# A change to a kernel

A Trainium2 kernel in raw Bass for eight cores. Each change is traced through the code before it is run; then its result is given, and at the end why.

## The inputs

From the reference program:

~~~python
D_MODEL = 1024
BATCH = 32
SEQ = 2048
DEPTH = 1
CHUNK = 64
EXPAND = 2
E_TOTAL = EXPAND * D_MODEL
E_POOL = E_TOTAL // 2
E_CONV = E_TOTAL // 2
POOL_WINDOWS = (2, 4, 8, 16)
N_POOL_GROUPS = len(POOL_WINDOWS)
POOL_GROUP = E_POOL // N_POOL_GROUPS
CONV_K = 3
N_BRANCHES = 2
RMS_EPS = 1e-6
IN_SPLITS = (E_POOL, E_POOL,
             E_CONV, E_CONV, E_CONV, E_CONV,
             D_MODEL, D_MODEL)
IN_WIDTH = sum(IN_SPLITS)
kernel_name = "hybrid_pool_shortconv_gated_merge_adaln"
def setup_inputs(seed: int = 0) -> dict:
    key = jax.random.key(seed)
    ks = jax.random.split(key, 16)
    f32 = jnp.float32
    nrm = lambda k, shape, sc: jax.random.normal(k, shape, f32) * sc
    return {
        "x": nrm(ks[0], (BATCH, SEQ, D_MODEL), 1.0),
        "c": nrm(ks[1], (BATCH, D_MODEL), 1.0),
        "ada_w": nrm(ks[2], (DEPTH, D_MODEL, 3 * D_MODEL), 0.2 * D_MODEL ** -0.5),
        "ada_b": nrm(ks[3], (DEPTH, 3 * D_MODEL), 0.02),
        "norm_g": 1.0 + nrm(ks[4], (DEPTH, D_MODEL), 0.05),
        "w_in": nrm(ks[5], (DEPTH, D_MODEL, IN_WIDTH), D_MODEL ** -0.5),
        "b_in": nrm(ks[6], (DEPTH, IN_WIDTH), 0.02),
        "pool_w": nrm(ks[7], (DEPTH, N_POOL_GROUPS, POOL_GROUP, POOL_GROUP), POOL_GROUP ** -0.5),
        "pool_scale": 1.0 + nrm(ks[8], (DEPTH, E_POOL), 0.1),
        "conv_w": nrm(ks[9], (DEPTH, CONV_K, E_CONV), CONV_K ** -0.5),
        "conv_b": nrm(ks[10], (DEPTH, E_CONV), 0.02),
        "w_out_a": nrm(ks[11], (DEPTH, E_POOL, D_MODEL), E_POOL ** -0.5),
        "w_out_b": nrm(ks[12], (DEPTH, E_CONV, D_MODEL), E_CONV ** -0.5),
        "w_o": nrm(ks[13], (DEPTH, D_MODEL, D_MODEL), D_MODEL ** -0.5),
        "final_g": 1.0 + nrm(ks[14], (D_MODEL,), 0.05),
    }
~~~

## The kernel

This version passes the check below. Parts that the changes do not touch are left out, as marked.

~~~python
import itertools
import numpy as np
from contextlib import ExitStack
import concourse.bass as bass
import concourse.mybir as mybir
from concourse.bass_utils import run_bass_kernel_spmd
F32 = mybir.dt.float32
BF16 = mybir.dt.bfloat16
F16 = mybir.dt.float16
I32 = mybir.dt.int32
AF = mybir.ActivationFunctionType
ALU = mybir.AluOpType
D = 1024
SEQ = 2048
NCORES = 8
TP = 1024
# ... lines 17 to 20 left out
FP = 2
# ... lines 22 to 25 left out
    def __init__(self, sem, keys, by=1):
        self.sem = sem
        self.by = by
        self.at = {key: (i + 1) * by for i, key in enumerate(keys)}
# ... lines 30 to 56 left out
        for n, (side, g) in enumerate(pool_steps(p)):
# ... lines 58 to 70 left out
    return key[0] in "zo" and not (key[0] == "z" and key[1] == 0 and key[2] < 8)
# ... lines 72 to 80 left out
        self.before = {key: keys[i - size] if i >= size else None for i, key in enumerate(keys)}
    def of(self, s):
        return [key for key in self.keys if self.slot[key] == s]
# ... lines 84 to 90 stand in the diff
    return ("WXY"[r], n)
def set_chunks(name):
    kind, j = name
    return {"A": (2 * j, 2 * j + 1), "B": (8 + 2 * j, 9 + 2 * j), "X": (24 + j, 32 + j),
# ... lines 95 to 101 stand in the diff
    return [weight_of(k) for k in keys if k[1] == 0]
def build_nc(nseq):
    NT = nseq * SEQ
    NPASS = NT // TP
    LAST = NPASS - 1
    order = weight_order()
    place = {w: n for n, w in enumerate(order)}
    rec_of, home = {}, {}
# ... lines 110 to 114 left out
    dt_in = lambda n, sh: nc.dram_tensor(n, sh, F32, kind="ExternalInput").ap()
    x_d = dt_in("x", [NT, D])
    xt_d = dt_in("xT", [8, 128, NT])
# ... lines 118 to 127 left out
    rec_d = nc.dram_tensor("rec", [40, 128, 4096], F16, kind="Internal").ap()
# ... lines 129 to 131 left out
    with ExitStack() as st:
        sbt = lambda n, sh, dt: st.enter_context(nc.sbuf_tensor("sb_" + n, sh, dt))
        pst = lambda n, sh, dt: st.enter_context(nc.psum_tensor("ps_" + n, sh, dt))
        def signal(name, keys, by=1):
            return Signal(st.enter_context(nc.semaphore(name)), keys, by)
        hT = [sbt("hT%d" % i, [128, 8, TP], F16) for i in range(2)]
        ya = sbt("ya", [128, 8, TP], F16)
        yb = sbt("yb", [128, 8, TP], F16)
        mg = sbt("mg", [128, 8, TP], BF16)
# ... lines 141 to 148 left out
        Asc = sbt("Asc", [128, 8, nseq], F32)
# ... lines 150 to 152 left out
        invc = sbt("invc", [128, 16], F32)
# ... lines 154 to 156 left out
        nwt = sbt("nwt", [128, 64], F32)
# ... lines 158 to 161 left out
        XT = sbt("xt", [128, 1024], F32)
        TB = sbt("tb", [128, 1024], F32)
        G = [sbt("g%d" % i, [128, 1024], F32) for i in range(2)]
# ... lines 165 to 167 left out
        V = [sbt("v_%d" % i, [128, TP + 2], F32) for i in range(2)]
# ... lines 169 to 174 left out
        wset_flat = [wreg[:, s * 3584:(s + 1) * 3584] for s in range(4)]
# ... lines 176 to 184 left out
        tst = [sreg[:, i * 2048:(i + 1) * 2048] for i in range(3)]
# ... lines 186 to 192 stand in the diff
        XNB = [rb[:, i * 512:(i + 1) * 512].bitcast(F16) for i in range(2)]
        pw = fgbc[:].bitcast(F16).rearrange("p (g k n) -> p g k n", g=4, k=2)
        wv_t = mg[:].bitcast(F16)
        stage = [XT, TB, T1[0], T1[1], T2[0], T2[1], T3[0], T3[1]]
# ... lines 197 to 220 left out
        def seq_of(p):
            return (p * TP) // SEQ
        def new_seq(p):
            return p > 0 and seq_of(p) != seq_of(p - 1)
        prods = products(FP)
        zr = Ring(prods, NZ, 2)
        stream = [k for k in prods if uses_weights(k)]
# ... lines 228 to 232 left out
        def keeps(n):
            p, w = stream[n][1], weight_of(stream[n])
            return p == 1 if w in late else p == 0
# ... lines 236 to 247 left out
        fast = [(p, i) for p in range(FP, NPASS) for i in range(40)]
        passes = range(FP, NPASS)
# ... lines 250 to 254 left out
        groups = [(p, g) for p in range(NPASS) for side, g in pool_steps(p) if side == "A"]
# ... lines 256 to 258 left out
        plain = [(p, t) for p, t in tiles if p < LAST or t < 6]
# ... lines 260 to 266 stand in the diff
        half_done = signal("half_done", (6, 7))
# ... lines 268 to 281 left out
        p7_done = signal("p7_done", fast)
        p4_done = signal("p4_done", fast)
        p3_done = signal("p3_done", fast)
        o_keys = [(p, side, q) for p in passes for q in range(4) for side in "ab"]
        halves = [(p, t, h) for p in range(FP - 1, LAST) for t in range(8) for h in range(2)]
        half_tail = signal("half_tail", halves)
# ... lines 288 to 290 left out
        c1_read = signal("c1_read", [k for k in fast if SETS[k[1]][0] not in "ab"])
        gate_out = signal("gate_out", [(p, g) for p in passes for g in range(4)])
        sig_out = signal("sig_out", [(p, j) for p in passes for j in range(8)])
        c22_out = signal("c22_out", fast)
        c12_out = signal("c12_out", fast)
        v_out = signal("v_out", convs1)
        b_out = signal("b_out", convs1)
        o_read = signal("o_read", o_keys)
# ... lines 299 to 308 stand in the diff
        cast_a = signal("cast_a", [("w", 0), ("w", 1)] + [(m, 1) for m in range(7)] + [(7, 0), (7, 1)])
        tap2_out = signal("tap2_out", convs)
        h_out = signal("h_out", nexts)
        st_sq = signal("st_sq", nexts)
        y_sq = signal("y_sq", plain)
# ... lines 314 to 327 left out
        wo_out = signal("wo_out", [(b, k) for b in range(nseq) for k in range(8)])
# ... lines 329 to 336 left out
        dma = lambda name, keys: signal("d_" + name, keys, 16)
# ... lines 338 to 346 stand in the diff
            fill_keys[10 + i] = ["adaw"] + [("wo", b, k) for b in range(nseq) for k in range(8) if k % 6 == i]
        fill = [dma("fill%d" % h, fill_keys[h]) for h in range(16)]
# ... lines 349 to 362 left out
        gb_in = dma("gb", range(nseq))
# ... lines 364 to 369 stand in the diff
        stored = [dma("st%d" % i, [k for k in plain if tile_slot(*k) == i]) for i in range(6)]
# ... lines 371 to 393 left out
            return rows_in[tile_slot(p, t)]
# ... lines 395 to 401 stand in the diff
            return fill[7 + made.index(name) % 3](name)
        def sums_at(name):
# ... lines 404 to 411 stand in the diff
            return (Z[2][:, 0:512], Z[2][:, 512:1024], Z[3][:, 0:512])[(i + p - FP + 1) % 3]
        def ago(p, i, n):
            if i >= n:
                return (p, i - n)
            return (p - 1, i + 40 - n) if p > FP else None
# ... lines 417 to 432 left out
        def closing(t, n):
            at = 32 + 12 * (t - 6) + n
# ... lines 435 to 459 left out
        def tensor(e):
# ... lines 461 to 596 left out
            def tail_half(p, t, h):
                if (t, h) != (0, 0):
                    e.wait_ge(*half_read((p, t - 1 + h, 1 - h)))
                else:
                    e.wait_ge(*mg_out((p, 7)))
                    e.wait_ge(*wo_out((seq_of(p), 7)))
# ... lines 603 to 609 left out
                ins.then_inc(half_tail.sem, 1)
            lo, hi = slice(0, 512), slice(512, 1024)
            def source(p, i):
                kind = SETS[i][0]
                a, sums = {"a": (ya, SY["a"]), "b": (yb, SY["b"])}.get(kind, (hT[p % 2], SH))
                return {"11": a[:, 0:4, lo], "12": a[:, 4:8, lo], "22": a[:, 4:8, hi], "S1": a[:, 0:4, hi],
                        "S2": sums[2], "S3": sums[3], "S4": sums[4]}
# ... lines 617 to 623 stand in the diff
                if ago(p, i, 2):
                    e.wait_ge(*first_read(ago(p, i, 2)))
                else:
# ... lines 627 to 633 stand in the diff
                product(pair_of(i)[:, hi], wset[slots_of[p, i]], 1, source(p, i)["11"], True).then_inc(p1_done.sem, 1)
# ... lines 635 to 640 stand in the diff
            def p5(p, i):
                if ago(p, i, 3):
                    e.wait_ge(*c12_out(ago(p, i, 3)))
# ... lines 644 to 646 left out
                product(side_bank(p, i), wset[slots_of[p, i]], 3, source(p, i)["S1"], True)
            def p7(p, i):
                e.wait_ge(*sq_out((p, i)))
# ... lines 650 to 655 stand in the diff
                e.wait_ge(*c22_out((p, i)))
                product(side_bank(p, i), wset[slots_of[p, i]], 0, source(p, i)["S4"], False).then_inc(p3_done.sem, 1)
# ... lines 658 to 677 left out
                    p7(p, i)
# ... lines 679 to 685 stand in the diff
                    for key in conv_keys(0, 1):
# ... lines 687 to 690 left out
                else:
                    e.wait_ge(*h_out((p, 7)))
# ... lines 693 to 746 left out
        def scalar(e):
# ... lines 748 to 758 left out
            def conv(p, j):
# ... lines 760 to 767 left out
                e.activation(out=T1[q][:], in_=z_of(kc)[:], func=AF.Identity, bias=c_bin(24 + j),
                             scale=1.0).then_inc(read_sem(kc), 1)
# ... lines 770 to 775 left out
                e.activation(out=T2[q][:], in_=z_of(kg)[:], func=AF.Silu, bias=c_bin(40 + j),
                             scale=1.0).then_inc(read_sem(kg), 1)
# ... lines 778 to 788 left out
            def pool_value(p, g):
                for ci in range(2):
                    key = ("z", p, 2 * g + ci)
                    e.wait_ge(*ready(key))
                    at = chans.index((p, 2 * g + ci))
                    if at >= 2:
                        e.wait_ge(*ya_out(chans[at - 2]))
                    e.activation(out=U[ci][:, 16:TP + 16], in_=z_of(key)[:], func=AF.Identity,
                                 bias=bfold[:, 2 * g + ci:2 * g + ci + 1], scale=1.0).then_inc(read_sem(key), 1)
            def pool_gate(p, g):
                for oi in range(2):
# ... lines 800 to 805 left out
                    e.activation(out=T1[tr.slot[use]][:], in_=z_of(key)[:], func=AF.Silu, bias=c_bin(8 + c),
                                 scale=1.0).then_inc(read_sem(key), 1)
# ... lines 808 to 810 left out
            def square_tile(p, t):
# ... lines 812 to 819 left out
                square(tile_of(p, t), 0, 1024, nwt[:, 16 + 8 * q:17 + 8 * q], y_sq, (p, t), XT if p >= FP - 1 else junk)
            def shift_next(p, k):
                b = seq_of(p)
                e.wait_ge(*xf_out((p, k)))
# ... lines 824 to 830 stand in the diff
                q, last = tr.slot[use], tr.before[use]
                keys = merge_keys(p, j)
                for zk, ok in ((keys[0], keys[1]), (keys[2], keys[3])):
# ... lines 834 to 842 left out
                    e.activation(out=(T1 if side_a else T2)[q][:], in_=z_of(key)[:], func=AF.Sigmoid,
                                 bias=c_bin(key[2]), scale=1.0).then_inc(read_sem(key), 1)
# ... lines 845 to 903 left out
            def part_out(p, i, c0, c1, of):
                kind, j = SETS[i]
                src, dst = pair_of(i)[:, 512:1024], second(p, i)[:, c0:c1]
                if kind in "ab":
                    e.activation(out=dst, in_=src, func=AF.Copy, scale=1.0 / Y_SCALE[kind]).then_inc(of.sem, 1)
                else:
                    b = bfold[:, 2 * j + 1:2 * j + 2] if kind == "A" else c_bin(set_chunks(SETS[i])[1])
                    e.activation(out=dst, in_=src, func=AF.Identity, bias=b, scale=1.0).then_inc(of.sem, 1)
# ... lines 912 to 914 left out
            def sq(p, i):
                kind, j = SETS[i]
# ... lines 917 to 923 stand in the diff
                    e.wait_ge(*(taps_out((p, j - 2, 0)) if j >= 2 else mg_out((p - 1, 6 + j))))
# ... lines 925 to 931 stand in the diff
                    e.wait_ge(*(o_out((p, "a", j - 1)) if j else st_sem(p - 1, 5)((p - 1, 5))))
                elif kind == "b":
                    e.wait_ge(*(o_out((p, "b", j - 1)) if j else ya_out((p, 7))))
                elif j >= 3:
# ... lines 936 to 940 left out
            def sr(p, i):
                e.wait_ge(*p7_done((p, i)))
                part_out(p, i, 512, 1024, sr_out)
            def c1(p, i):
                kind, j = SETS[i]
                if kind in "ab":
                    return
                dst, func, bias = first(i)
# ... lines 949 to 955 stand in the diff
# ... lines 956 to 959 left out
                e.activation(out=dst, in_=pair_of(i)[:], func=func, bias=bias, scale=1.0).then_inc(c1_read.sem, 1)
# ... lines 961 to 964 left out
            def gate(p, g):
                e.wait_ge(*c12_out((p, 6 * g + 3)))
                e.activation(out=G[1][:], in_=G[1][:], func=AF.Silu).then_inc(gate_out.sem, 1)
            def merge_gate(p, i):
                t = second(p, i)
                e.wait_ge(*c12_out((p, i)))
                e.activation(out=t[:], in_=t[:], func=AF.Sigmoid).then_inc(sig_out.sem, 1)
            def fast_pass(p):
                for i in range(40):
                    n, r = divmod(i, 3)
                    if ago(p, i, 1):
                        sr(*ago(p, i, 1))
# ... lines 977 to 982 stand in the diff
                    if ago(p, i, 2) and SETS[ago(p, i, 2)[1]][0] == "M":
                        merge_gate(*ago(p, i, 2))
                    if 0 < i <= 24 and r == 0:
# ... lines 986 to 992 stand in the diff
                    if i in NEXT_AT and p < LAST:
                        shift_next(p + 1, NEXT_AT[i])
            for p in passes:
                fast_pass(p)
            sr(LAST, 39)
            merge_gate(LAST, 38)
            def square_piece(t, n, c0, c1):
                e.wait_ge(*p_add((t, n)))
                square(tile_of(LAST, t), c0, c1, closing(t, n), p_sq, (t, n), XT)
# ... lines 1002 to 1005 left out
            e.activation(out=nwt[:, 60:61], in_=invc[:, 0:1], func=AF.Sqrt)
# ... lines 1007 to 1017 left out
            e.activation(out=tile_of(LAST, 7)[:, 0:512], in_=T1[0][:, 0:512], func=AF.Copy,
                         scale=closing(7, root_col["y"])).then_inc(p_out_a.sem, 1)
            e.wait_ge(*p_out_a((7, 0)))
            e.dma_start(out=y_d[NT - 128:NT, 0:512], in_=tile_of(LAST, 7)[:, 0:512]).then_inc(end_stored.sem, 16)
        def vector(e):
            def form(name, k1, k2):
                at = made.index(name)
                o = sums_at(name)
                if at >= 3:
                    e.wait_ge(*t_kept(made[at - 3]))
                if 24 <= at < 27:
                    e.wait_ge(*(ya_out((1, 6 + at - 24)) if at < 26 else st_sq((2, 7))))
                if name[0] == "A":
                    e.wait_ge(*evicted(("fold", name[1], 0)))
                    e.wait_ge(*evicted(("fold", name[1], 1)))
                    c1, c2 = [hT[1][:, 2 * name[1] + i, :] for i in range(2)]
                else:
                    e.wait_ge(*w_in(wn[k1]))
                    e.wait_ge(*w_in(wn[k2]))
                    c1, c2 = w_flat(wn[k1]), w_flat(wn[k2])
                e.tensor_tensor(out=o[:, 0:512], in0=c2[:, 0:512], in1=c1[:, 0:512], op=ALU.subtract).then_inc(t_out.sem, 1)
                e.tensor_tensor(out=o[:, 1024:1536], in0=c2[:, 512:1024], in1=c2[:, 0:512],
                                op=ALU.subtract).then_inc(t_out.sem, 1)
                e.wait_ge(*t_out((name, 1)))
                e.tensor_tensor(out=o[:, 512:1024], in0=c2[:, 512:1024], in1=o[:, 0:512],
                                op=ALU.subtract).then_inc(t_out.sem, 1)
                e.wait_ge(*t_out((name, 3)))
                e.tensor_tensor(out=o[:, 1536:2048], in0=c1[:, 512:1024], in1=o[:, 512:1024],
                                op=ALU.subtract).then_inc(t_out.sem, 1)
# ... lines 1047 to 1052 left out
            def conv(p, j, chains):
                q = tr.slot["conv", p, j]
                kc, kv, kg, kb = conv_keys(p, j)
                v, t3 = V[q], T3[q]
# ... lines 1057 to 1097 left out
            def pool_value(p, g):
                for ci in range(2):
                    c = 2 * g + ci
                    u = U[ci]
                    at = chans.index((p, c))
# ... lines 1103 to 1110 left out
            def chain_steps(p, g, ci):
# ... lines 1112 to 1116 left out
                at = chans.index((p, c))
# ... lines 1118 to 1164 left out
            def merge(p, j):
# ... lines 1166 to 1182 left out
                                               op0=ALU.mult, op1=ALU.mult).then_inc(read_sem(kb), 1)
# ... lines 1184 to 1198 stand in the diff
                e.wait_ge(*wo_there(b, k))
                e.tensor_tensor(out=wo[:, k, :], in0=wo[:, k, :], in1=gbc1 if b else gbc0, op=ALU.mult).then_inc(wo_out.sem, 1)
# ... lines 1201 to 1206 left out
            def var_tile(p, t):
                s = nwt[:, 16 + 8 * (t % 2):17 + 8 * (t % 2)]
                e.wait_ge(*y_sq((p, t)))
# ... lines 1210 to 1283 left out
            def three_sums(a, sums, of):
                a11, a21, a22 = a[:, 0:4, 0:512], a[:, 0:4, 512:1024], a[:, 4:8, 512:1024]
                e.tensor_tensor(out=sums[3], in0=a11, in1=a21, op=ALU.subtract).then_inc(of(3)[0], 1)
# ... lines 1287 to 1289 left out
                e.tensor_tensor(out=sums[2], in0=a21, in1=a11, op=ALU.subtract).then_inc(of(2)[0], 1)
# ... lines 1291 to 1297 stand in the diff
                    e.wait_ge(*t_kept(("Y", 7)))
                    e.wait_ge(*y_sq((p - 2, 7)))
                    e.wait_ge(*wo_out((0, 7)))
# ... lines 1301 to 1307 stand in the diff
                if side == "a":
# ... lines 1309 to 1311 left out
                three_sums(ya if side == "a" else yb, SY[side], lambda n: sy_out((p, side, n)))
            def y_sum4(p, side):
                y = ya if side == "a" else yb
                e.wait_ge(*sy_out((p, side, 2)))
                e.tensor_tensor(out=SY[side][4], in0=y[:, 4:8, 0:512], in1=SY[side][2],
                                op=ALU.subtract).then_inc(sy_out.sem, 1)
# ... lines 1318 to 1322 left out
            def gate():
# ... lines 1324 to 1326 left out
                e.tensor_tensor(out=XF[1][:, 0:512].bitcast(BF16)[0:nseq, :], in0=z_of(key)[0:nseq, :],
                                in1=XF[0][0:nseq, :], op=ALU.add).then_inc(read_sem(key), 1)
# ... lines 1329 to 1379 left out
            def c12(p, i):
                e.wait_ge(*p3_done((p, i)))
                complete(p, i, second(p, i)[:, 0:512], c12_out)
            def o_first(p, i):
                side, q = SETS[i]
                t = T1[0] if side == "a" else T2m[2 * q % 3]
                e.wait_ge(*(c1_read((p, 24 + 4 * q)) if side == "a" else sig_out((p, 2 * q))))
                e.wait_ge(*p4_done((p, i)))
                e.scalar_tensor_tensor(out=t[:], in0=pair_of(i)[:], scalar=1.0 / Y_SCALE[side], in1=t[:], op0=ALU.mult,
                                       op1=ALU.mult).then_inc(o_read.sem, 1)
# ... lines 1390 to 1400 stand in the diff
                if two and SETS[two[1]][0] in "ab":
                    o_second(*two)
                    if SETS[two[1]][0] == "b":
                        merged(two[0], 2 * SETS[two[1]][1] + 1)
                if one and SETS[one[1]][0] in "ab":
                    o_first(*one)
                    if SETS[one[1]][0] == "b":
                        merged(one[0], 2 * SETS[one[1]][1])
            def add_half(p, t, h):
                d = tile_of(p, t)[:, h * 512:(h + 1) * 512]
                e.wait_ge(*xn_sem(p, t)((p, t)))
                e.wait_ge(*half_tail((p, t, h)))
                e.tensor_tensor(out=d, in0=Z[3][:, 512:1024], in1=d, op=ALU.add).then_inc(half_read.sem, 1)
            def fast_pass(p):
                def v_mult(n):
# ... lines 1416 to 1421 left out
                    e.wait_ge(*c12_out((p, 3 * n + 1)))
                    e.wait_ge(*c1_read((p, 3 * n + 1)))
# ... lines 1424 to 1432 left out
                def b_mult(n):
                    e.wait_ge(*taps_out((p, n, 0)))
                    e.wait_ge(*c12_out((p, 3 * n + 2)))
                    e.tensor_tensor(out=T1[n % 2][:], in0=T1[n % 2][:], in1=TB[:], op=ALU.mult).then_inc(b_out.sem, 1)
                def b_branch(n):
                    e.wait_ge(*b_out((p, n)))
                    e.wait_ge(*c1_read((p, 3 * n + 2)))
                    e.scalar_tensor_tensor(out=yb[:, n, :], in0=T1[n % 2][:], scalar=Y_SCALE["b"], in1=T2[n % 2][:],
                                           op0=ALU.mult, op1=ALU.mult).then_inc(yb_out.sem, 1)
# ... lines 1442 to 1448 stand in the diff
                    else:
                        e.memset(u[:, 0:16], 0.0).then_inc(halo_u.sem, 1)
                        e.wait_ge(*(c22_out if ci else c1_read)((p, 6 * g)))
# ... lines 1452 to 1457 left out
                def a_branch(g, oi):
                    c = 2 * g + oi
                    e.wait_ge(*res_out((p, c, 0 if p % 2 else 2)))
                    e.wait_ge(*(gate_out((p, g)) if oi else c1_read((p, 6 * g + 3))))
# ... lines 1462 to 1472 left out
                for n in range(9):
# ... lines 1474 to 1478 left out
                    if n > 0:
                        v_mult(n - 1)
                        if 1 < n < 8:
# ... lines 1482 to 1489 stand in the diff
                        add_half(p - 1, 0, 1)
# ... lines 1491 to 1515 left out
                tap(7, 0)
# ... lines 1517 to 1535 stand in the diff
                    h_sums(p + 1)
            for p in passes:
# ... lines 1538 to 1543 stand in the diff
            o_second(LAST, 39)
# ... lines 1545 to 1609 left out
        def gpsimd(e):
# ... lines 1611 to 1646 left out
            def root_tile(p, t):
                s = nwt[:, 16 + 8 * (t % 2):17 + 8 * (t % 2)]
# ... lines 1649 to 1654 stand in the diff
            e.memset(mhalf[:], -0.5).then_inc(const_out.sem, 1)
            e.memset(ident[:], 0.0).then_inc(const_out.sem, 1)
            e.wait_ge(*const_out("zero"))
            e.affine_select(out=ident[:], in_=ident[:], pattern=[[-1, 128]], compare_op=ALU.not_equal, fill=1.0,
# ... lines 1659 to 1689 left out
            for p in passes:
                for n in range(1, 8):
# ... lines 1692 to 1698 stand in the diff
            def load_w(n):
                if n >= len(stream) or from_input(n):
                    return
                w = weight_of(stream[n])
                e.wait_ge(*ready(stream[n - NSLOT]))
# ... lines 1704 to 1716 left out
            def load_rows(p, t):
# ... lines 1718 to 1732 left out
                elif p > FP:
                    e.wait_ge(*(st_sq((p, t - 1)) if t else st_sq((p - 1, 7))))
                    if p > FP + 1 or t > 1:
                        e.wait_ge(*(y_sq((p - 2, t - 2)) if t > 1 else y_sq((p - 3, 7))))
                elif t >= 2:
# ... lines 1738 to 1745 stand in the diff
                at = xf_slot(p, k)
                before = [n for n in nexts[0:nexts.index((p, k))] if xf_slot(*n) == at]
                if before:
# ... lines 1749 to 1755 stand in the diff
                e.wait_ge(*rs_kept(p))
                e.wait_ge(*chain_end(p - 1))
                e.dma_start(out=rb[:, 0:1024], in_=rs_d[p:p + 1, :].to_broadcast([128, 1024])).then_inc(rb_in.sem, 16)
# ... lines 1759 to 1761 left out
            def load_tile(p, t):
# ... lines 1763 to 1767 left out
                elif p == LAST and t >= 2:
                    e.wait_ge(*p3_done((LAST - 1, 38)))
# ... lines 1770 to 1781 left out
            def keep_wo(k):
# ... lines 1783 to 1785 left out
                e.dma_start(out=wob_d[k], in_=wo[:, k, :]).then_inc(fill[10 + k % 6].sem, 16)
            def load_wo(b, k):
                if k == 0:
                    e.wait_ge(*half_tail((b * (SEQ // TP) - 1, 7, 1)))
                    for i in range(8):
                        e.wait_ge(*wo_there(0, i))
                if k >= 6:
                    e.wait_ge(*wo_out((b, k - 6)))
                e.dma_start(out=wo[:, k, :], in_=wob_d[k]).then_inc(fill[10 + k % 6].sem, 16)
            def store_sums(name):
                e.wait_ge(*t_out((name, 4)))
                e.dma_start(out=rec_d[rec_of[name]][:, 2048:4096], in_=sums_at(name)).then_inc(
                    fill[7 + made.index(name) % 3].sem, 16)
            def keep_folded(g):
                store_sums(("A", g))
                store_sums(("B", g))
                e.wait_ge(*evicted(("fold", g, 0)))
                e.wait_ge(*evicted(("fold", g, 1)))
# ... lines 1804 to 1810 stand in the diff
                    for c in set_chunks(name):
                        n = kept_in[name[0] if name[0] in "ab" else "z", c]
                        e.wait_ge(*kept[n % NSLOT](n))
            def load_set(p, i):
                s = slots_of[p, i]
                if p == FP and i < 4:
                    low, high = 7168 * s, 7168 * (s + 1)
                    for k in range(NSLOT):
                        if 2048 * k < high and 2048 * (k + 1) > low:
                            n = max(m for m in range(len(stream)) if m % NSLOT == k)
                            e.wait_ge(*ready(stream[n]))
# ... lines 1822 to 1827 left out
                    if high > 24576:
# ... lines 1829 to 1837 stand in the diff
                elif i + 2 < 40:
                    load_set(p, i + 2)
                elif p < LAST:
                    load_set(p + 1, i - 38)
            def fast_pass(p):
                for i in range(24):
# ... lines 1844 to 1849 left out
                    if r == 2:
                        if 2 <= n < 7:
                            load_tile(p - 1, n + 1)
# ... lines 1853 to 1871 stand in the diff
                    if i in (35, 36):
                        load_tile(p, i - 35)
                    if i == 37 and p + 2 <= LAST:
# ... lines 1875 to 1881 stand in the diff
            for n in range(4):
                e.dma_start(out=wst[n], in_=ws_d[place[weight_of(stream[n])]]).then_inc(w_copy[n].sem, 16)
            for h in range(16):
                e.dma_start(out=astage[h], in_=adaw_d[h // 2][h % 2]).then_inc(fill[h].sem, 16)
            for p in range(FP):
# ... lines 1887 to 1925 left out
                for j in range(8):
# ... lines 1927 to 1945 left out
                    if p == 0 and j == 7:
# ... lines 1947 to 1955 stand in the diff
# ... lines 1956 to 1977 left out
def _host_layout(inputs, nseq, ncores, order):
# ... lines 1979 to 1989 left out
    adaw = np.ascontiguousarray(ada_w[:, 0:2048].reshape(8, 128, 2, 8, 128).transpose(3, 2, 1, 0, 4))
    adaw = adaw.reshape(8, 2, 128, 1024)
# ... lines 1992 to 2024 left out
~~~

## The check

Each version is built for the chip and then run in the instruction-level simulator with its race detector on. The run must end, and the outputs must be finite and agree with the reference within bounds. A version can fail by a data race, a semaphore race, a deadlock, NaN or inf, wrong values, a read of memory that it has not written, or a refusal by the build. The simulator fills memory that was never written with NaN and refuses most reads of bytes that still belong to an earlier tile.

## Change 1, to the kernel above

~~~diff
--- before.py
+++ after.py
@@ -84,7 +84,7 @@
 def set_name(i):
     if i >= 24:
         q, r = divmod(i - 24, 4)
-        return (("M", 2 * q), ("a", q), ("M", 2 * q + 1), ("b", q))[r]
+        return (("M", 2 * q), ("M", 2 * q + 1), ("a", q), ("b", q))[r]
     n, r = divmod(i, 3)
     if r == 0:
         return ("AB"[n % 2], n // 2)
@@ -95,7 +95,8 @@
             "Y": (40 + j, 16 + j), "M": (48 + j, 56 + j), "a": (2 * j, 2 * j + 1), "b": (2 * j, 2 * j + 1)}[kind]
 SETS = [set_name(i) for i in range(40)]
 Y_SCALE = {"a": 0.0625, "b": 0.015625}
-NEXT_AT = {27: 0, 29: 1, 30: 2, 32: 3, 33: 4, 35: 5, 36: 6, 38: 7}
+NEXT_AT = {28: 0, 29: 1, 31: 2, 32: 3, 34: 4, 35: 5, 37: 6, 38: 7}
+AT_NEXT = {k: i for i, k in NEXT_AT.items()}
 NEXT_OLD = ({2: (0, 1), 3: (2,), 4: (3, 4), 5: (5,), 6: (6, 7)}, {0: (0,), 1: (1,), 2: (2,), 3: (3,), 4: (4,), 5: (5,), 6: (6, 7)})
 def weight_order():
     keys = [k for k in products(1) if uses_weights(k) and k[0] in "zo"]
@@ -186,7 +187,7 @@
         tst_m = [b[:, 0:1024].bitcast(F16) for b in (U[0], U[1], TB)]
         junk = sreg[:, 6144:7168].bitcast(BF16)
         gbc0 = sreg[:, 7168:8192].bitcast(BF16)
-        gbc1 = XT[:, 0:512].bitcast(BF16)
+        gbc1 = mg[:, 5, :]
         XTs = [XT, TB]
         XF = G
         rb = SB
@@ -260,7 +261,9 @@
         seqs = list(range(nseq))
         nexts = [(p, k) for p in range(1, NPASS) for k in range(8)]
         def xf_slot(p, k):
-            return k % 2 if p <= FP else 0
+            return k % 2
+        def xf_of(p, k):
+            return G[k % 2][:] if p <= FP or k % 2 == 0 else mg[:, 6:8, :].rearrange("p k n -> p (k n)").bitcast(F32)
         z_done = [signal("z_done%d" % s, zr.of(s) + [k for k in closing_z if closing_at[k] == s]) for s in range(NZ)]
         z_read = [signal("z_read%d" % s, zr.of(s) + [k for k in closing_z if closing_at[k] == s]) for s in range(NZ)]
         ada_done = signal("ada_done", range(8))
@@ -299,10 +302,11 @@
         o_out = signal("o_out", o_keys)
         half_read = signal("half_read", halves)
         s_out = signal("s_out", [(p, i) for p in passes for i in (3, 1, 2, 4)])
-        sy_out = signal("sy_out", [(p, side, i) for p in passes for side in "ab" for i in (3, 1, 2, 4)])
+        sy_out = signal("sy_out", [(p, side, i) for p in passes for side, i in
+                                    [(s, n) for s in "ab" for n in (3, 1, 2)] + [("a", 4), ("b", 4)]])
         made = [n for g in (3, 2, 1, 0) for n in (("A", g), ("B", g))]
         made += [("XY"[i], j) for j in range(8) for i in range(2)]
-        made += [n for j in range(8) for n in [("M", j)] + ([("a", j // 2), ("b", j // 2)] if j % 2 == 0 else [])]
+        made += [("M", j) for j in range(8)]
         t_out = signal("t_out", [(name, i) for name in made for i in (1, 2, 3, 4)])
         xs_sq = signal("xs_sq", range(8))
         sc_out = signal("sc_out", ["silu"])
@@ -338,9 +342,15 @@
         cv_in = dma("cv", ["in"])
         ct_in = dma("ct", ["in"])
         slots_of = {k: (3, 0, 1, 2)[k[1] % 4] for k in fast}
+        branch_sets = [(FP, i) for i in range(40) if SETS[i][0] in "ab"]
         fill_keys = {h: ["adaw"] for h in range(16)}
         for s in range(4):
-            fill_keys[s] = ["adaw"] + [k for k in fast if slots_of[k] == s]
+            fill_keys[s] = ["adaw"]
+            for k in fast:
+                if slots_of[k] == s:
+                    fill_keys[s] += [k, k + ("B12",)] if k in branch_sets else [k]
+        for i in range(2):
+            fill_keys[4 + i] = ["adaw"] + branch_sets[i::2]
         for i in range(3):
             fill_keys[7 + i] = ["adaw"] + [name for n, name in enumerate(made) if n % 3 == i]
         for i in range(6):
@@ -364,6 +374,7 @@
         wo_in = [dma("wo%d" % k, ["in"]) for k in range(8)]
         xt_in = [dma("xt%d" % i, [k for k in nexts if (k[1] % 6 if k[0] == 1 else k[1] % 2 if k[0] <= FP else 0) == i])
                  for i in range(2)]
+        ws_out = signal("ws_out", [k + (n,) for k in branch_sets for n in (1, 3, 2, 4)])
         rs_kept = dma("rs", range(1, NPASS))
         rb_in = dma("rb", range(1, NPASS))
         xf_in = [dma("xf%d" % i, [k for k in nexts if xf_slot(*k) == i]) for i in range(2)]
@@ -395,7 +406,9 @@
         def st_sem(p, t):
             return stored[tile_slot(p, t)]
         def set_in(key):
-            return fill[slots_of[key]](key)
+            return fill[slots_of[key]](key + ("B12",) if key in branch_sets else key)
+        def sums_kept(key):
+            return fill[4 + branch_sets.index(key) % 2](key)
         def wo_there(b, k):
             return fill[10 + k % 6](("wo", b, k))
         def t_kept(name):
@@ -404,8 +417,7 @@
             return (tst_m if made.index(name) >= 24 else tst)[made.index(name) % 3]
         def taken(n):
             w = weight_of(stream[n])
-            formed = keeps(n) if w[0] == "z" else stream[n][1] == 1
-            return t_out((home[w][0], 4)) if formed and w[0] != "f" else None
+            return t_out((home[w][0], 4)) if w[0] == "z" and keeps(n) else None
         def pair_of(i):
             return Z[i % 2]
         def side_bank(p, i):
@@ -617,7 +629,7 @@
             def sum_made(p, i, n):
                 if i == 0:
                     e.wait_ge(*s_out((p, n)))
-                elif i in (25, 27):
+                elif i in (26, 27):
                     e.wait_ge(*sy_out((p, SETS[i][0], n)))
             def p1(p, i):
                 e.wait_ge(*set_in((p, i)))
@@ -627,7 +639,7 @@
                     e.wait_ge(*evicted(zr.of(i)[-1]))
                 if i == 0:
                     e.wait_ge(*h_out((p, 7)))
-                elif i == 25:
+                elif i == 26:
                     e.wait_ge(*ya_out((p, 7)))
                 elif i == 27:
                     e.wait_ge(*yb_out((p, 7)))
@@ -635,6 +647,8 @@
             def p6(p, i):
                 e.wait_ge(*s1_out((p, i)))
                 sum_made(p, i, 2)
+                if (p, i) in branch_sets:
+                    e.wait_ge(*ws_out((p, i, 2)))
                 product(pair_of(i)[:, hi], wset[slots_of[p, i]], 4, source(p, i)["S2"], False).then_inc(p6_done.sem, 1)
             def p2(p, i):
                 product(pair_of(i)[:, lo], wset[slots_of[p, i]], 2, source(p, i)["12"], False)
@@ -650,6 +664,8 @@
                 product(pair_of(i)[:, hi], wset[slots_of[p, i]], 5, source(p, i)["S3"], False).then_inc(p7_done.sem, 1)
             def p4(p, i):
                 e.wait_ge(*sr_out((p, i)))
+                if (p, i) in branch_sets:
+                    e.wait_ge(*ws_out((p, i, 4)))
                 product(pair_of(i)[:, hi], wset[slots_of[p, i]], 6, source(p, i)["22"], False).then_inc(p4_done.sem, 1)
             def p3(p, i):
                 sum_made(p, i, 4)
@@ -679,7 +695,7 @@
             def closing_free(t):
                 if t >= 4:
                     return evicted(("tail", LAST, t - 4))
-                return (c1_read((LAST, 38)), c12_out((LAST, 38)), o_read((LAST, "b", 3)), c12_out((LAST, 39)))[t]
+                return (o_read((LAST, "a", 3)), c12_out((LAST, 38)), o_read((LAST, "b", 3)), c12_out((LAST, 39)))[t]
             opening()
             for p in range(FP):
                 if p == 0:
@@ -824,7 +840,7 @@
                 if p == 1:
                     e.wait_ge(*fold_kept[k // 2](1))
                     e.wait_ge(*t_out((("A", k // 2), 4)))
-                e.activation(out=hT[p % 2][:, k, :], in_=XF[xf_slot(p, k)][:], func=AF.Identity, scale=1.0,
+                e.activation(out=hT[p % 2][:, k, :], in_=xf_of(p, k), func=AF.Identity, scale=1.0,
                              bias=mod[:, k, b:b + 1]).then_inc(h_out.sem, 1)
             def merge(p, j):
                 use = ("merge", p, j)
@@ -917,7 +933,7 @@
                 if kind == "A":
                     e.wait_ge(*ya_out(chans[chans.index((p, 2 * j + 1)) - 2]))
                     if p == FP and j == 0:
-                        e.wait_ge(*t_kept(made[37]))
+                        e.wait_ge(*t_kept(made[31]))
                 elif kind == "B":
                     e.wait_ge(*(ya_out((p, 2 * j - 1)) if j else h_out((p, 7))))
                 elif kind == "X":
@@ -925,7 +941,7 @@
                 elif kind == "Y":
                     if (p, j) == (FP, 0):
                         e.wait_ge(*st_sq((p, 7)))
-                        e.wait_ge(*t_kept(made[38]))
+                        e.wait_ge(*t_kept(made[29]))
                     else:
                         e.wait_ge(*(b_out((p, j - 1)) if j else b_out((p - 1, 7))))
                 elif kind == "a":
@@ -949,7 +965,7 @@
                 if kind == "A":
                     e.wait_ge(*ya_out(chans[chans.index((p, 2 * j)) - 2]))
                     if p == FP and j == 0:
-                        e.wait_ge(*t_kept(made[39]))
+                        e.wait_ge(*t_kept(made[30]))
                 elif kind == "B":
                     e.wait_ge(*(ya_out((p, 2 * j - 2)) if j else h_out((p, 6))))
                 elif kind in "XY":
@@ -977,6 +993,8 @@
                     s1(p, i)
                     if i < 24 and r == 1 and p < LAST:
                         square_next(p + 1, n)
+                    if i == 25:
+                        e.activation(out=nwt[:, 61:62], in_=invc[:, 0:1], func=AF.Sigmoid)
                     if ago(p, i, 1):
                         c1(*ago(p, i, 1))
                     sq(p, i)
@@ -986,7 +1004,7 @@
                         tap2(p, n - 1)
                     if i < 24 and r == 1 and n > 0:
                         square_tile(p - 1, n - 1)
-                    if i == 24:
+                    if i == 26:
                         square_tile(p - 1, 7)
                     if i < 24 and r == 2 and n % 2 == 1:
                         gate(p, n // 2)
@@ -1184,15 +1202,12 @@
                 e.wait_ge(*evicted(ka))
                 e.wait_ge(*evicted(kb))
                 e.tensor_tensor(out=mg[:, j, :], in0=V[q][:, 0:TP], in1=T2[q][:], op=ALU.add).then_inc(mg_out.sem, 1)
-                if p == 1 and j % 2 == 0:
-                    for side in "ab":
-                        form((side, j // 2), ("o", 1, side, j), ("o", 1, side, j + 1))
             def scale_next(p, k):
                 b = seq_of(p)
-                xf = XF[xf_slot(p, k)]
+                xf = xf_of(p, k)
                 e.wait_ge(*xf_in[xf_slot(p, k)]((p, k)))
                 e.wait_ge(*rb_in(p))
-                e.scalar_tensor_tensor(out=xf[:], in0=xf[:], scalar=Asc[:, k, b:b + 1], in1=rb[:, 0:1024],
+                e.scalar_tensor_tensor(out=xf, in0=xf, scalar=Asc[:, k, b:b + 1], in1=rb[:, 0:1024],
                                        op0=ALU.mult, op1=ALU.mult).then_inc(xf_out.sem, 1)
             def scale_wo(b, k):
                 e.wait_ge(*gb_in(b))
@@ -1291,7 +1306,7 @@
             def h_sums(p):
                 e.wait_ge(*h_out((p, 7)))
                 if p > FP:
-                    e.wait_ge(*p7_done((p - 1, 38)))
+                    e.wait_ge(*p7_done((p - 1, 37)))
                 else:
                     e.wait_ge(*t_kept(("Y", 6)))
                     e.wait_ge(*t_kept(("X", 7)))
@@ -1301,7 +1316,7 @@
                 three_sums(hT[p % 2], SH, lambda n: s_out((p, n)))
             def h_sum4(p):
                 if p > FP:
-                    e.wait_ge(*p3_done((p - 1, 38)))
+                    e.wait_ge(*p3_done((p - 1, 37)))
                 e.wait_ge(*s_out((p, 2)))
                 e.tensor_tensor(out=SH[4], in0=hT[p % 2][:, 4:8, 0:512], in1=SH[2], op=ALU.subtract).then_inc(s_out.sem, 1)
             def y_sums(p, side):
@@ -1390,11 +1405,15 @@
             def o_second(p, i):
                 side, q = SETS[i]
                 t = T1[1] if side == "a" else T2m[(2 * q + 1) % 3]
-                e.wait_ge(*(c1_read((p, 26 + 4 * q)) if side == "a" else sig_out((p, 2 * q + 1))))
+                e.wait_ge(*(c1_read((p, 25 + 4 * q)) if side == "a" else sig_out((p, 2 * q + 1))))
                 e.wait_ge(*c12_out((p, i)))
                 e.tensor_tensor(out=t[:], in0=second(p, i)[:, 0:1024], in1=t[:], op=ALU.mult).then_inc(o_out.sem, 1)
             def merged(p, j):
                 e.wait_ge(*(o_out if j % 2 else o_read)((p, "b", j // 2)))
+                if j == 5 and new_seq(p):
+                    e.wait_ge(*wo_out((seq_of(p), 7)))
+                if j >= 6 and p < LAST:
+                    e.wait_ge(*h_out((p + 1, 7)))
                 e.tensor_tensor(out=mg[:, j, :], in0=T1[j % 2][:], in1=T2m[j % 3][:], op=ALU.add).then_inc(mg_out.sem, 1)
             def branches(p, i):
                 one, two = ago(p, i, 1), ago(p, i, 2)
@@ -1442,7 +1461,7 @@
                 def halo(g, ci):
                     c, u = 2 * g + ci, U[ci]
                     if p == FP and g == 0:
-                        e.wait_ge(*t_kept(made[(39, 37)[ci]]))
+                        e.wait_ge(*t_kept(made[(30, 31)[ci]]))
                     e.wait_ge(*ya_out(chans[chans.index((p, c)) - 2]))
                     if p % 2 == 1:
                         e.tensor_copy(out=u[:, 0:16], in_=Uh[:, c, :]).then_inc(halo_u.sem, 1)
@@ -1482,8 +1501,8 @@
                             norm_tile(p - 1, n - 2)
                         some(chains, 1)
                     else:
+                        branches(p, 0)
                         h_sum4(p)
-                        branches(p, 0)
                     if n == 8:
                         break
                     if n == 1:
@@ -1517,19 +1536,21 @@
                 b_mult(7)
                 b_branch(7)
                 for i in range(26, 40):
+                    if i == 28:
+                        y_sum4(p, "b")
+                    if p < LAST and i in NEXT_AT:
+                        scale_next(p + 1, NEXT_AT[i])
                     complete_ago(i)
                     branches(p, i)
                     if i == 26:
-                        y_sum4(p, "a")
                         y_sums(p, "b")
                     if i == 27:
-                        y_sum4(p, "b")
+                        y_sum4(p, "a")
+                    if i == 29:
                         norm_tile(p - 1, 6)
                         var_tile(p - 1, 7)
-                    if i == 28:
+                    if i == 31:
                         norm_tile(p - 1, 7)
-                    if p < LAST and i in NEXT_AT:
-                        scale_next(p + 1, NEXT_AT[i])
                     if new_seq(p) and 28 <= i < 36:
                         scale_wo(seq_of(p), i - 28)
                 if p < LAST:
@@ -1538,6 +1559,7 @@
                 fast_pass(p)
             c22(LAST, 39)
             c12(LAST, 38)
+            o_second(LAST, 38)
             o_first(LAST, 39)
             merged(LAST, 6)
             c12(LAST, 39)
@@ -1649,6 +1671,16 @@
                 e.wait_ge(*y_var((p, t)))
                 e.tensor_tensor(out=nwt[:, 17 + 8 * (t % 2):18 + 8 * (t % 2)], in0=s, in1=mhalf[:, 0:1],
                                 op=ALU.pow).then_inc(y_rs.sem, 1)
+            def form_branch_sums(p, i):
+                w = wset_flat[slots_of[p, i]]
+                b22, b11, b21, t1, t2, t3, t4 = [w[:, m * 512:(m + 1) * 512] for m in range(7)]
+                e.wait_ge(*set_in((p, i)))
+                e.tensor_tensor(out=t1, in0=t4, in1=b11, op=ALU.subtract).then_inc(ws_out.sem, 1)
+                e.tensor_tensor(out=t3, in0=b22, in1=t4, op=ALU.subtract).then_inc(ws_out.sem, 1)
+                e.wait_ge(*ws_out((p, i, 1)))
+                e.tensor_tensor(out=t2, in0=b22, in1=t1, op=ALU.subtract).then_inc(ws_out.sem, 1)
+                e.wait_ge(*ws_out((p, i, 2)))
+                e.tensor_tensor(out=t4, in0=b21, in1=t2, op=ALU.subtract).then_inc(ws_out.sem, 1)
             def root_row(p):
                 e.wait_ge(*st_var(p))
                 e.tensor_tensor(out=stat[:, 2, :], in0=stat[:, p % 2, :], in1=mhalf[:], op=ALU.pow).then_inc(st_rs.sem, 1)
@@ -1692,7 +1724,14 @@
                     root_tile(p - 1, n - 1)
                 if p < LAST:
                     root_row(p + 1)
-                root_tile(p - 1, 7)
+                if p == FP:
+                    for q in range(4):
+                        form_branch_sums(p, 26 + 4 * q)
+                        form_branch_sums(p, 27 + 4 * q)
+                        if q == 0:
+                            root_tile(p - 1, 7)
+                else:
+                    root_tile(p - 1, 7)
             for t in range(6):
                 root_tile(LAST, t)
         def sync(e):
@@ -1738,8 +1777,6 @@
                     e.wait_ge(*st_sq((p, t - 2)))
                 else:
                     e.wait_ge(*st_sq((p - 1, 7)))
-                if t == 0 and p - 2 >= FP and new_seq(p - 2):
-                    e.wait_ge(*wo_out((seq_of(p - 2), 7)))
                 src = x_d[p * TP:(p + 1) * TP, :].rearrange("(q t) d -> t q d", t=8)[t]
                 e.dma_start(out=stat_tile(p, t)[:], in_=src).then_inc(xt_sem(p, t).sem, 16)
             def load_columns(p, k):
@@ -1749,7 +1786,9 @@
                     e.wait_ge(*h_out(before[-1]))
                 if p > FP and k == 0:
                     e.wait_ge(*ya_out((p - 1, 6)))
-                e.dma_start(out=XF[at][:], in_=xt_d[k][:, p * TP:(p + 1) * TP]).then_inc(xf_in[at].sem, 16)
+                if p > FP and k == 1:
+                    e.wait_ge(*half_tail((p - 2, 7, 1)))
+                e.dma_start(out=xf_of(p, k), in_=xt_d[k][:, p * TP:(p + 1) * TP]).then_inc(xf_in[at].sem, 16)
             def spread_rows(p):
                 e.wait_ge(*st_rs(p))
                 e.dma_start(out=rs_d[p].rearrange("(q t) -> q t", t=8), in_=stat[:, 2, :]).then_inc(rs_kept.sem, 16)
@@ -1804,7 +1843,8 @@
                 for i in range(2):
                     e.dma_start(out=kept_place(("f", 2 * g + i)), in_=hT[1][:, 2 * g + i, :]).then_inc(fold_kept[g].sem, 16)
             def kept_all(name):
-                e.wait_ge(*t_kept(name))
+                if name[0] not in "ab":
+                    e.wait_ge(*t_kept(name))
                 if name[0] == "A":
                     e.wait_ge(*fold_kept[name[1]](1))
                 else:
@@ -1829,9 +1869,21 @@
                         e.wait_ge(*st_sem(0, 7)((0, 7)))
                 else:
                     e.wait_ge(*p3_done(ago(p, i, 4)))
+                if ago(p, i, 4) in branch_sets:
+                    e.wait_ge(*sums_kept(ago(p, i, 4)))
                 if p == FP:
                     kept_all(SETS[i])
+                if (p, i) in branch_sets:
+                    e.dma_start(out=wset_flat[s][:, 0:1536], in_=rec_d[i][:, 512:2048]).then_inc(fill[s].sem, 16)
+                    e.dma_start(out=wset_flat[s][:, 3072:3584], in_=rec_d[i][:, 0:512]).then_inc(fill[s].sem, 16)
+                    return
+                if (FP, i) in branch_sets:
+                    e.wait_ge(*sums_kept((FP, i)))
                 e.dma_start(out=wset_flat[s], in_=rec_d[i][:, 512:4096]).then_inc(fill[s].sem, 16)
+            def keep_sums(p, i):
+                e.wait_ge(*ws_out((p, i, 4)))
+                e.dma_start(out=rec_d[i][:, 2048:4096],
+                            in_=wset_flat[slots_of[p, i]][:, 1536:3584]).then_inc(fill[4 + branch_sets.index((p, i)) % 2].sem, 16)
             def load_ahead(p, i):
                 if (p, i) == (FP, 0):
                     load_set(p, 2)
@@ -1853,19 +1905,22 @@
                         if n < 7 and p < LAST:
                             load_rows(p + 1, n + 1)
                 for i in range(24, 40):
-                    if p < LAST and i - 1 in NEXT_AT and NEXT_AT[i - 1] < 7:
-                        load_columns(p + 1, NEXT_AT[i - 1] + 1)
+                    if p < LAST and i - 1 in NEXT_AT and NEXT_AT[i - 1] < 6:
+                        load_columns(p + 1, NEXT_AT[i - 1] + 2)
                     load_ahead(p, i)
+                    if (p, i) in branch_sets:
+                        keep_sums(p, i)
                     if i == 24 and p < LAST:
                         load_columns(p + 1, 0)
                         spread_rows(p + 1)
+                        load_columns(p + 1, 1)
                     if i == 25 and new_seq(p):
                         load_gate_row(seq_of(p))
                     if new_seq(p) and 26 <= i < 34:
                         load_wo(seq_of(p), i - 26)
-                    if i == 28:
+                    if i == 30:
                         store_tile(p - 1, 6)
-                    if i == 29:
+                    if i == 32:
                         store_tile(p - 1, 7)
                     if p == LAST and 29 <= i < 35:
                         load_tile(p, i - 27)
@@ -1875,7 +1930,7 @@
                         load_rows(p + 2, 0)
             def load_gate_row(b):
                 if b > 0:
-                    e.wait_ge(*y_sq((b * (SEQ // TP) - 1, 7)))
+                    e.wait_ge(*half_tail((b * (SEQ // TP) - 1, 7, 1)))
                 e.dma_start(out=gbc1 if b else gbc0, in_=gd_d[b:b + 1, :].to_broadcast([128, 1024])).then_inc(gb_in.sem, 16)
             for t in range(8):
                 e.dma_start(out=stage[t][:], in_=x_d[t * 128:(t + 1) * 128, :]).then_inc(rows_in[t].sem, 16)
@@ -1947,9 +2002,6 @@
                         load_rows(2, 1)
                     if p == 1:
                         store_sums(("M", j))
-                        if j % 2 == 0:
-                            store_sums(("a", j // 2))
-                            store_sums(("b", j // 2))
                     if p == 1 and j == 5:
                         load_set(FP, 0)
             for p in passes:
~~~

### Trace

1. Hunks in order.
- `set_name`: order becomes M at 24+4q and 25+4q, a at 26+4q, b at 27+4q.
- `NEXT_AT` is re-timed; `AT_NEXT` is new.
- `gbc1` moves from XT to `mg[:, 5, :]`; the odd `xf_of` buffer moves to mg[6:8].
- `sy_out` is re-ordered; `made` shrinks to 8+16+8 = 32 names.
- `branch_sets`, `fill_keys[0..5]`, `ws_out`, `set_in`, `sums_kept` and `taken` serve branch-weight sums formed on GpSimd.
- Tensor: `sum_made`, `p1`, `p6`, `p4` and `closing_free` use new indices or waits.
- Scalar: `xf_of`, `made[29..31]`, a dummy Sigmoid into `nwt[:, 61:62]`, `square_tile` at i = 26.
- Vector: `merge` loses a/b forms; `h_sums`/`h_sum4` wait on set 37; `merged` gains waits; the last-pass tail gains `o_second(LAST, 38)`.
- GpSimd: `form_branch_sums`. Sync: `load_columns`, `kept_all`, `load_set`, `keep_sums`, store times, gate row.

2. Is the sum formula right? `form` makes T1 = c2lo−c1lo, T3 = c2hi−c2lo, T2 = c2hi−T1, T4 = c1hi−T2. `form_branch_sums` has t4 holding the block from `rec_d[i][:, 0:512]` (columns 3072:3584) and computes t1 = t4−b11, t3 = b22−t4, t2 = b22−t1, t4 = b21−t2. These match. The t4 overwrite waits `ws_out((p, i, 2))`; key order (1,3,2,4) makes that the third count, so both readers of old t4 have finished. Operands are fp16 SBUF, legal on GpSimd.

3. Are the two loads of a branch set counted? `fill_keys[s]` gives k and k+("B12",), 32 in all, and `set_in` waits the later key, so both have landed. `p6` (index 4) waits ws_out 2, which implies 1 and 3; `p4` (index 6) waits 4. `p5` (index 3) carries no `ws_out` wait of its own; the tensor loop order is left out, although the definitions run p6, p2, p5. No fault shows there.

4. Slot reuse: sets 26, 30, 34, 38 have i%4 = 2, slot 1; sets 27...39 have slot 2. Loading (2,30) waits p3_done(2,26) and sums_kept((2,26)). Loading (3,2) has ago 4 = (2,38), also covered. Loading (3,26) waits sums_kept((2,26)) before reading rec. On `fill[4]`, 30's store follows the wait for 26's, so counts do not mix.

5. Does sync or gpsimd lock at pass 2? `keep_sums(2,26)` waits for gpsimd, which needs set 26, issued at i = 24. Gpsimd then forms 27 and blocks in `root_tile(1,7)` until `var_tile` at vector i = 29, which needs c12(27) and c22(28). Neither needs set 30's sums. No cycle.

6. Staging names: indices 29, 30, 31 map by %3 to TB, U[0], U[1]. The Y wait uses made[29], the A first uses made[30], the A second uses made[31], and halo uses (30, 31)[ci]. All match.

7. mg as staging: the first odd load waits half_tail((p−2,7,1)); for the load of pass 3 that is (1,7,1), the last reader of the old mg. `merged` j ≥ 6 waits h_out((p+1,7)). mg[6:8] is 2048 bf16 = 1024 fp32. gbc1 in mg[5] is loaded after half_tail, and `merged` j = 5 waits wo_out k = 7. Closed.

8. Y sums: vector emits a 3,1,2, then b 3,1,2 at i = 26, a 4 at i = 27, b 4 at the head of i = 28, the order of the `sy_out` keys. Set 27's p3 needs only the last of these, and vector's i = 28 completion comes after it. Closed.

9. Index literals after re-ordering. Now SETS[36] = ("M",6), [37] = ("M",7), [38] = ("a",3), [39] = ("b",3). `h_sums` moved 38→37. `closing_free(0)` moved to o_read a3, the reader of Z[0]. The vector tail adds `o_second(LAST, 38)`. Did every literal 38 move? The scalar tail, outside every hunk, still reads `sr(LAST, 39)` then `merge_gate(LAST, 38)`.

10. Running scalar at the end of LAST = 7: at i = 38, ago 2 = 36, M6, gated; at i = 39, ago 2 = 37, M7, gated. All eight sig_out increments for the pass are then issued. After the loop, `merge_gate(LAST, 38)` runs on set 38, formerly M7, now ("a",3). Its body is `t = second(p, i)`, `e.wait_ge(*c12_out((p, i)))`, then an in-place Sigmoid on `t[:]`. Set 38's second tile is the branch product that `part_out` and `complete` write.

11. Who else touches that tile? Vector's tail runs c12(LAST,38), then `o_second(LAST, 38)`, which reads `second(p, i)[:, 0:1024]` after c1_read(37) and c12_out(38). Scalar's write waits c12_out(38) alone. Neither o_second waits sig_out on side a nor does the gate wait o_out. Scalar and Vector are independent engines, ordered only by semaphores per the Trainium skill's architecture page. Could same-engine order close it? No: one access is on ACT, the other on DVE, both released by the same increment.

12. Could a build error come first? `second(p, i)` returns a sliceable tile for side a, since `part_out` and `o_second` slice it, so the activation is well formed. sig_out gets one count too many, after its last key, which no printed wait needs. Values would be damaged as well if Sigmoid landed first, but the unordered pair exists on every schedule.

13. Weighing: the GpSimd sums, mg staging and re-indexed waits close on printed lines. The stale `merge_gate(LAST, 38)` is certain to execute and conflicts with the vector read of the same tile. The forecast is a data race, with wrong values as its consequence.

Verdict before the run: it fails with a data race (chance of passing: 4 in 100).

### Result

The version failed with a data race.

~~~text
RaceCondition: Single-core race (core 0)
READ(sb_xn2) without proper synchronization with prior op WRITE(sb_xn2) which is Activation instruction #1417, but this READ is only synchronized with Activation instructions through #1416.
Prior Instruction I-16526 : ACT Activation out=[dt.float32@sb_xn2_set:[[1024, 128], [1, 1024]]] in=[dt.float32@sb_xn2_set:[[1024, 128], [1, 1024]], 0, 1, 0] func=ActivationFunctionType.Sigmoid  update:S[sig_out]++1
Current Instruction I-21557 : DVE TensorTensor out=[dt.float32@sb_t1_1_set:[[1024, 128], [1, 1024]]] in=[dt.float32@sb_xn2_set:[[1024, 128], [1, 1024]], dt.float32@sb_t1_1_set:[[1024, 128], [1, 1024]]] op=AluOpType.mult  update:S[o_out]++1
~~~

## Trying a fix

Steps 9 to 11 found it: ACT instruction #1417, the Sigmoid in place on sb_xn2 that increments sig_out, is the tail's merge_gate(LAST, 38). The DVE multiply into sb_t1_1 is o_second(LAST, 38), synchronized only through #1416. Set 38 is now ("a", 3), so the gate must go.

~~~diff
--- before.py
+++ after.py
@@ -1014,5 +1014,4 @@
                 fast_pass(p)
             sr(LAST, 39)
-            merge_gate(LAST, 38)
             def square_piece(t, n, c0, c1):
                 e.wait_ge(*p_add((t, n)))
~~~

Inside fast_pass, i = 38 gates set 36 and i = 39 gates set 37, so the two last M sets are already served and sig_out ends exactly on its last key. Without the tail call nothing on ACT rewrites set 38's product before o_second reads it. No printed wait needs the extra count. The remaining risk is a second fault in the closing part of the last pass, much of which is left out, that this race hid. Chance of passing: 85 in 100.

The patched version passed the check.

The run confirms that the tail's `merge_gate(LAST, 38)` was the fault and that no second one was hidden behind it in the simulator; the patched version was not run on a chip. The patch cures the fault by deleting a stray write. It adds no wait and gives up no overlap and no part of the change. No hunk was tested alone, so none is proven by itself.

## Why change 1 failed

The rule is from the Trainium skill's architecture page: engines are ordered only by semaphores. Before the change the same call gated M7, and side b's `o_second` waited for `sig_out((p, 2 * q + 1))`. A chip could be harmed too: both accesses wait for the same `c12_out` count and no semaphore puts one after the other, so a Sigmoid landing before or during the multiply corrupts the product (not run).

The trace in hindsight. The forecast was right, and steps 9 to 11 decided it. Step 11 counts only the wait in the body of `merge_gate`. The scalar stream must also pass `sr(LAST, 39)` and its `p7_done` wait first, but that does not place the Sigmoid after the multiply. Step 13 overstates when it says that the sums and waits close on printed lines, since some of those lines are left out. Recounted: side a with q = 3 waits `c1_read` of 25 + 12 = 37, `made` has 8 + 16 + 8 = 32 names, and set 30 shares slot 1 with 26.

Steps 3, 5 and 8 rest on left-out lines: the tensor loop that places p5, `complete_ago`, and the call that makes the first a sums. The patched version keeps every hunk of the change, so in the simulator its pass settles the doubts on the GpSimd sums, the mg staging and the `sy_out` order. It does not settle them for a chip.

To carry over. When a table of work items is re-ordered, search every engine's prologue and tail for literal item numbers and check which kind each now names, above all calls that skip the kind test used inside the loop.
